# A change to a kernel

A Trainium2 kernel in raw Bass. Each change is traced through the code before it is run; then its result is given, and at the end why.

## The inputs

From the reference program:

~~~python
D_MODEL = 1024
BATCH = 1
SEQ = 256
DEPTH = 2
HEAD_DIM = 64
ATTN_HEADS = 8
ATTN_WIDTH = ATTN_HEADS * HEAD_DIM
GLA_HEADS = 4
GLA_DK = 64
GLA_DV = 128
GLA_K_WIDTH = GLA_HEADS * GLA_DK
GLA_V_WIDTH = GLA_HEADS * GLA_DV
GLA_GATE_RANK = 16
GLA_TAU = 16.0
GLA_CHUNK = 64
MIX_WIDTH = ATTN_WIDTH + GLA_V_WIDTH
IN_WIDTH = 3 * ATTN_WIDTH + 2 * GLA_K_WIDTH + 2 * GLA_V_WIDTH + GLA_GATE_RANK
D_FF = -(-8 * D_MODEL // (3 * 256)) * 256
ROPE_THETA = 500000.0
ROPE_DIM = HEAD_DIM // 4
DILATED_PATTERNS = ((128, 1), (512, 4), (2048, 16))
N_PATTERNS = len(DILATED_PATTERNS)
N_KEYS = DILATED_PATTERNS[0][0] // DILATED_PATTERNS[0][1] + 1
Q_BLOCK = 128
RMS_EPS = 1e-6
F32 = jnp.float32
DEPTH_2 = 1
N_HEADS_FOX = 8
N_HEADS_MOBA = 8
FOX_WIDTH = N_HEADS_FOX * HEAD_DIM
MOBA_WIDTH = N_HEADS_MOBA * HEAD_DIM
MIX_WIDTH_2 = FOX_WIDTH + MOBA_WIDTH
IN_WIDTH_2 = 3 * FOX_WIDTH + 3 * MOBA_WIDTH + N_HEADS_FOX
MOBA_BLOCK = 256
MOBA_TOPK = 3
MOBA_Q_CHUNK = 64
TOP_K = 4
def setup_inputs(seed=0):
    out = dict(first_inputs(seed))
    for name, value in second_inputs(seed + 1).items():
        if name != "x":
            out[name + "_2"] = value
    return out
def setup_inputs(seed=0):
    import zlib
    import numpy as np
    out = dict(_drawn_inputs(seed))
    spreads = {}
    factors = {'b_ada_2': 4.525,
     'g_pre_mix_2': 6.004,
     'g_post_mix_2': 5.861,
     'b_forget_2': 8.0,
     'rel_bias_2': 3.91,
     'g_pre_ffn_2': 2.726,
     'g_post_ffn_2': 8.0,
     'b_router_2': 6.478,
     'b_gate_up_2': 8.0,
     'b_down_2': 52.876}
    for name, (base, spread) in spreads.items():
        noise = np.random.default_rng([zlib.crc32(name.encode()), seed]).standard_normal(out[name].shape)
        drawn = base * np.exp(spread * noise) if base else spread * noise
        out[name] = jnp.asarray(drawn.astype(out[name].dtype))
    for name, factor in factors.items():
        out[name] = (out[name] * factor).astype(out[name].dtype)
    return out
~~~

## The kernel

This version passes the check below. Parts that the changes do not touch are left out, as marked.

~~~python
# ... lines 1 to 3 stand in the diff
from concourse import mybir
P = 128
S = 256
T = S // P
D = 1024
KD = D // P
L = 2
HD = 64
AH = 8
# ... lines 13 to 19 left out
NE, TOPK = 32, 4
SLOTS = 64
PARTS = S // SLOTS
FIRST = 1
MIXED = -(-(NE + FIRST * (PARTS - 1)) // 2)
SAME = S * TOPK // (SLOTS + 1)
LEAD = (NE - SAME) // 2
LEADS = 3, LEAD - 1
# ... lines 28 to 33 stand in the diff
ROPE = 16
THETA = 500000.0
BUCKETS, MAXDIST = 32, 128
ALIGN = 32
BANK = 512
SLOT = 4096
DENSE_SLOTS = 3
# ... lines 41 to 43 left out
DN_BLOCKS = 3
# ... lines 45 to 50 left out
ADA_STEPS = 3 * D // ADA_W * KD
# ... lines 52 to 61 left out
for _name, _n in (("ident", P), ("before", P), ("before_pair", P), ("iota", LISTED), ("over", 1), ("upto_full", 1),
# ... lines 63 to 70 left out
def constants():
    c = {k: np.zeros((P, b - a), np.float32) for k, (a, b) in CONST.items()}
    i = np.arange(P)
    c["ident"][i, i] = 1
    half = ROPE // 2
    for h in range(0, P, HD):
        for d in range(half):
            c["rotate"][h + d + half, h + d] = -1
            c["rotate"][h + d, h + d + half] = 1
    c["upto"][:] = i[:, None] <= i[None, :]
    c["before"][:] = i[:, None] < i[None, :]
    c["flip"][i, P - 1 - i] = 1
    inv = np.float32(THETA) ** (-(np.arange(half, dtype=np.float32) * np.float32(2)) / np.float32(ROPE))
# ... lines 84 to 110 left out
    part, e, never = i // NE, i % NE, 4.0 * S
# ... lines 112 to 114 left out
    order = part // 2 * NE + e
# ... lines 116 to 119 left out
    for h in range(2):
        c["bias_to"][i // NE % 2 == h, h * SLOTS:(h + 1) * SLOTS] = 1
# ... lines 122 to 124 left out
PER = dict(
# ... lines 126 to 132 left out
    gla_diff=LEVELS, gla_abs=LEVELS, gla_decay=LEVELS, gla_qe=LEVELS, gla_ke=LEVELS,
    gla_scores=LEVELS + 1, gla_merged=LEVELS + 1, gla_done=1, gla_square=1, zeros_set=1,
    mix_done=OUT_CHUNKS + 1, dn_done=DN_CHUNKS + 1, gu_done=GU_CHUNKS, silu_done=GU_CHUNKS, act_done=GU_CHUNKS,
    ht_coarse=2, ht_fine=2 + T, w_coarse=len(IN_SPLIT) + 1 + GU_CHUNKS + DN_CHUNKS,
    w_fine=len(IN_SPLIT) + 1 + GU_CHUNKS + DN_CHUNKS, hidden_t=GU_CHUNKS,
    hidden_coarse=GU_CHUNKS, hidden_fine=GU_CHUNKS,
    c_silu=1, ada_used=ADA_STEPS, ada_mod=2, ada_rows=1, ada_cols=1,
# ... lines 140 to 146 stand in the diff
EARLY, DEALT = (2, 1), (5, 3, 3, 2, 3, 2, 2, 1)
assert sum(EARLY) + DEALT[0] == KD and sum(DEALT[1:4]) == KD and sum(DEALT[4:]) == KD
MIX_AT, MIX_TILE = (1, OUT_CHUNKS + 1), (OUT_CHUNKS, OUT_CHUNKS + 1)
DN_TAIL = DN_CHUNKS - 2
DN_AT, DN_TILE = [n + 1 + (n >= DN_TAIL) for n in range(DN_CHUNKS)], (DN_TAIL + 1, DN_CHUNKS + 1)
PRE_MIX, ATTN, GLA, POST_MIX, PRE_FFN, POST_FFN = range(6)
IN_ORDER_2 = (0, 1, 2, 3, 5, 4)
USED_2 = [("q_proj", L, 1), ("k_proj", L, 1), ("v_proj", L, 1), ("q_proj", L, 2), ("v_proj", L, 2)]
EXPERT_SLOT, SPARE_SLOT = (0, 1, 3, 4, 2, 5), (RING, RING + 1)
EXPERT_SLOTS = RING + len(SPARE_SLOT)
FIRST_UP, FIRST_DOWN = ((3, 4, 2, 5), (0, 1, 3, 4)), ((SPARE_SLOT[0], 2), (SPARE_SLOT[1], 5))
FIRST_LOADS = [sum(s == n for pair in FIRST_UP + FIRST_DOWN for s in pair) for n in range(EXPERT_SLOTS)]
EXPERT_RING = (0, 1, 3, 4, SPARE_SLOT[0], 2, SPARE_SLOT[1], 5)
def expert_slots():
    at, filled, groups, plan = 0, list(FIRST_LOADS), [[0] * EXPERT_SLOTS for _ in LEADS], {}
    def take(slots):
        out = []
        for s in slots:
# ... lines 165 to 167 left out
    for m in range(1, LEAD + 1):
        if m in LEADS:
            slots = [EXPERT_RING[(at + n) % EXPERT_SLOTS] for n in range(CHUNKS_SAME)]
            plan["single", LEADS.index(m)] = [(s, filled[s], tuple(g[s] for g in groups)) for s in slots]
            for s in slots:
# ... lines 173 to 175 left out
        plan["mixed", m] = take([EXPERT_RING[(at + n % ring) % EXPERT_SLOTS] for n in range(CHUNKS_MIXED)])
        at += CHUNKS_MIXED
    return plan
EXPERT_PLAN = expert_slots()
# ... lines 180 to 189 left out
def program(nc, A, const, out):
    ctx = ExitStack()
    with ctx:
# ... lines 193 to 198 left out
        def pb(name):
            return ctx.enter_context(nc.psum_tensor(name, [P, 2, BANK], F32))
        X = sb("X", [P, T, D])
        XN = sb("XN", [P, T, D])
# ... lines 203 to 213 left out
        POSTG = sb("POSTG", [P, 2, D])
# ... lines 215 to 220 left out
        eps, half = sb("eps", [P, 8]), sb("half", [P, 8])
# ... lines 222 to 225 left out
        PA, PB, PC, PD = (pb(n) for n in ("PA", "PB", "PC", "PD"))
# ... lines 227 to 229 left out
        ident = k_("ident")
# ... lines 231 to 234 left out
        gl = lambda a, n: gla[:, a:a + n]
        V = [ar(5120, AW), gl(6656, AW)]
        GKT = gl(0, 512).rearrange("p (a s) -> p a s", a=2)
        GQ, GB, DIFF, EDEC = (gl(1024 + 512 * n, 512).rearrange("p (a s) -> p a s", a=2) for n in range(4))
        LA = EDEC
        QE = gl(3072, 1024).rearrange("p (u a s) -> p u a s", u=2, a=2)
        KE = ring[:, 5, 1024:2048].rearrange("p (u a s) -> p u a s", u=2, a=2)
        GV, GRS = (gl(4096 + 1024 * n, 1024).rearrange("p (t n) -> p t n", t=T) for n in (0, 1))
        MERGED = ring[:, 5, 0:T * GH * P].rearrange("p (t h n) -> p t h n", t=T, h=GH)
        ACROSS = gl(6144, 512).rearrange("p (h n) -> p h n", h=GH)
# ... lines 245 to 249 left out
        INC_LAYER = [half_rows(ring_r[:, 5, 2 * D:3 * D]), ACTC[:, 4 * D // S:5 * D // S, :]]
        INC_BLOCK = [ACTC[:, 2 * D // S:3 * D // S, :], ACTC[:, 4 * D // S:5 * D // S, :]]
        GROWS = ring[0:NROWS, RING - 1, 0:P]
        OUTC, OUTF = ACTC[:, KD:2 * KD, :], ACTF[:, 0:KD, :]
        SG = gl(FB * S, 2 * P * T).rearrange("p (t n) -> p t n", t=T)
        HID = gl(FB * S + 2 * P * T, 4 * P * T).rearrange("p (u t n) -> p u t n", u=2, t=T)
        ADAB = prob[:, :, :].rearrange("p a n -> p (a n)").rearrange("p (u n) -> p u n", u=ADA_BUFFERS)
        ASUM = ring[:, 5, 0:3 * D]
        JUNK = [gl(FB * S, D), prob[:, :, :].rearrange("p a n -> p (a n)")[:, 0:D]]
        MINMAX, SUM, RSUM = (soft[:, n, :] for n in range(3))
        QF, KF, VF = (ar(0, 1024).rearrange("p (b s) -> p b s", s=S), ar(1024, 1024).rearrange("p (b s) -> p b s", s=S),
                      [ar(3072 + AW * t, AW) for t in range(T)])
        r5 = lambda a, n: ring[:, 5, a:a + n]
        GATES = [r5(3 * D, D), r5(2 * D, D)]
        QB, KB, VB = (r5(0, 1024).rearrange("p (b s) -> p b s", s=S), r5(1024, 1024).rearrange("p (b s) -> p b s", s=S),
                      [r5(3072 + AW * t, AW) for t in range(T)])
        BIAS_B = gl(0, AH * 3 * P).rearrange("p (h n) -> p h n", h=AH)
        BIAS_F = gl(AH * 3 * P, AH * 3 * P).rearrange("p (h n) -> p h n", h=AH)
        FLIPPED = BIAS_F
        ADAROWS = gl(0, 2 * D)
        WF = sb("WF", [P, KD, AH])
        WR = sb("WR", [P, KD, NE])
        REL = sb("REL", [BUCKETS + 1, AH])
        DIST = gla[0:AH, 2 * D:2 * D + 2 * S]
# ... lines 274 to 277 left out
        brow = sb("brow", [P, NE + AH])
        LF = sb("LF", [P, 3, T, AH])
        ROWS = XN[:, :, :].rearrange("p t (c r i) -> p t c r i", r=UP_ROWS, i=P)
# ... lines 281 to 283 left out
        YP = POSTG[:, 0, :]
        WT = ar(0, S)
        SELG = ar(256, S).rearrange("p (t e n) -> p t e n", t=T, e=2)
        WG = ar(512, S).rearrange("p (t e n) -> p t e n", t=T, e=2)
        arena_slot = ar(FB * S - SLOT, SLOT)
        expert_slot = [ring[:, s, :] for s in range(RING)] + [consts_slot[:, :], arena_slot]
        BIASES = gl(0, D)
# ... lines 291 to 297 stand in the diff
        RK = gl(6432, T * P).rearrange("p (t n) -> p t n", t=T)
        GATE = gl(6688, T * P).rearrange("p (t n) -> p t n", t=T)
        PERM = gl(6944, LISTED)
        FLAGS, PLACES = gl(7016, 2), gl(7018, 4)
        NPAIRS, FIRST_FULL = gl(7120, 3), gl(7124, 2)
        PAIRF = gl(7024, MIXED)
        OTHER = gl(7048, LISTED)
        LISTS = 4 + LISTED
        rt = gl(4 * D, T * (5 * NE + 32 + P)).rearrange("p (t n) -> p t n", t=T)
        LOG = lambda t: rt[:, t, 0:NE]
        HOT = lambda t: rt[:, t, NE:5 * NE].rearrange("p (j e) -> p j e", j=TOPK)
        TOP = lambda t: rt[:, t, 5 * NE:5 * NE + 8]
        TOPF = lambda t: rt[:, t, 5 * NE + 8:5 * NE + 8 + TOPK]
        PROBS = lambda t: rt[:, t, 5 * NE + 16:5 * NE + 16 + TOPK]
        TSUM = lambda t, n: rt[:, t, 5 * NE + 24 + n:5 * NE + 25 + n]
        MASK = lambda t: rt[:, t, 5 * NE + 32:5 * NE + 32 + P]
# ... lines 314 to 316 left out
        S_ = {}
# ... lines 318 to 320 left out
        for name in (*PER, *PERG, "chunk_used"):
# ... lines 322 to 324 left out
        (rel_ready, small_loaded, dist_done, dist_copied, dist_stored, flipped_loaded, flipped_done, bias_b_ready,
# ... lines 326 to 328 left out
         items_ready, gated_rows, bias_coarse, bias_chosen) = (sem(n) for n in (
# ... lines 330 to 333 left out
             "parted_t zeroed_parted perm_ready items_done items_ready gated_rows bias_coarse bias_chosen").split())
        wfull = [sem(f"weights_loaded_{s}") for s in range(DENSE_SLOTS)]
        afull = [sem(f"ada_loaded_{s}") for s in range(ADA_BUFFERS)]
        ident_loaded, const_loaded, x_loaded, gains_loaded, narrow_loaded = (
            sem(n) for n in ("ident_loaded", "const_loaded", "x_loaded", "gains_loaded", "narrow_loaded"))
# ... lines 339 to 343 left out
        def pair_(name, G, k):
            return S_[name], G * PERG[name] + k
# ... lines 346 to 353 left out
        def split(l, k):
            width = SLOT
            if k < OUT:
                i, to = (IN_SPLIT_2 if l is L else IN_SPLIT)[k], DENSE_SLOTS + k % 2
            elif k == OUT:
                i, to = IN_CHUNKS + OUT_CHUNKS - 1, DENSE_SLOTS + 1
            else:
                n = k - GU
                i, to = IN_CHUNKS + OUT_CHUNKS + n, DENSE_SLOTS + n % 2
                if k >= DN:
                    width = min(DN_BLOCKS, FB - DN_BLOCKS * (k - DN)) * D
# ... lines 365 to 367 left out
        def gate_up_bank(i):
            return PC if i == 0 else (PD, PA)[i % 2]
        def st(row, ev, a, b):
            return stat[:, row, 8 * ev + a:8 * ev + b]
        def attention(h):
            n = h % AH
            q, k, val, bias, pair = (QF, KF, VF, BIAS_F, PC) if h < AH else (QB, KB, VB, BIAS_B, PB)
# ... lines 375 to 398 left out
        def _(sp):
# ... lines 400 to 443 left out
            def used(n):
# ... lines 445 to 460 left out
            def load_mixed(m, others, behind):
                G, start = m + others, m * CHUNKS_MIXED + others * CHUNKS_SAME
                slots = [s for s, _, _ in EXPERT_PLAN["mixed", m if isinstance(m, int) else LEAD]]
# ... lines 464 to 472 left out
            def load_one(h, lead, group):
                G, start = h + lead, lead * CHUNKS_MIXED + h * CHUNKS_SAME
                slots = [s for s, _, _ in EXPERT_PLAN["single", group]]
# ... lines 476 to 497 left out
        def _(pool):
            steps = [0]
            def inverse_rms(l, ev, a, b, squares, ready):
# ... lines 501 to 505 left out
                nc.gpsimd.tensor_tensor(st(2, ev, a, b), st(1, ev, a, b), half[:, a:b], ALU.pow).then_inc(ready, 1)
# ... lines 507 to 512 left out
            nc.gpsimd.memset(half[:, :], -0.5).then_inc(filled, 1)
# ... lines 514 to 518 left out
            with pool.Fori(0, L) as l:
# ... lines 520 to 539 left out
                pool.dma_start(POSTG[:, 0, :], row("mix_post_norm").broadcast_to((P, D))).then_inc(S_["post_gains"], 16)
                pool.dma_start(POSTG[:, 1, :], row("ffn_post_norm").broadcast_to((P, D))).then_inc(S_["post_gains"], 16)
# ... lines 542 to 553 left out
            pool.dma_start(WF[:, :, :], A["w_in_2"][0, :, IN_CHUNKS * BANK:].rearrange("(c p) n -> p c n", p=P)) \
                .then_inc(narrow_loaded, 16)
            pool.dma_start(WR[:, :, :], A["w_router_2"][0].rearrange("(c p) n -> p c n", p=P)).then_inc(narrow_loaded, 16)
            steps[0] = T
            for n in range(2):
                pool.dma_start(ADAROWS[:, n * D:(n + 1) * D], A["b_ada_2"][0:1, (3 * n + 2) * D:(3 * n + 3) * D]
                               .broadcast_to((P, D))).then_inc(ada_rows_loaded, 16)
            pool.dma_start(POSTG[:, 0, :], A["g_post_mix_2"].broadcast_to((P, D))).then_inc(gates_loaded, 16)
            pool.dma_start(POSTG[:, 1, :], A["g_post_ffn_2"].broadcast_to((P, D))).then_inc(gates_loaded, 16)
# ... lines 563 to 576 left out
            pool.dma_start(BD, A["b_down_2"][0]).then_inc(narrow_loaded, 16)
            norms(L, 1, POST_FFN, None)
        @block.scalar
        def _(act):
# ... lines 581 to 587 left out
            def square(src, t, ev, done):
                A_(JUNK[t], src, ACT.Square, scale=D ** -0.5, accum_out=st(0, ev, t, t + 1)).then_inc(S_[done], 1)
# ... lines 590 to 607 left out
            def fill_ht(l, n, halves=range(2)):
                for half in halves:
                    act.wait_ge(*upto(("transposed_a", "transposed_b")[half], l, n + 1))
# ... lines 611 to 623 left out
            def coarse(l, k):
# ... lines 625 to 631 left out
                A_(to, w, ACT.Copy).then_inc(S_["w_coarse"], 1)
# ... lines 633 to 650 left out
            def decay(l, n):
# ... lines 652 to 657 left out
                A_(EDEC[:, :, :], DIFF[:, :, :], ACT.Exp, scale=-1.0 / TAU).then_inc(S_["gla_decay"], 1)
# ... lines 659 to 662 left out
            act.dma_start(brow[:, 0:NE], A["b_router_2"].broadcast_to((P, NE))).then_inc(small_loaded, 16)
            act.dma_start(brow[:, NE:NE + AH], A["b_forget_2"].broadcast_to((P, AH))).then_inc(small_loaded, 16)
            with act.Fori(0, L) as l:
# ... lines 666 to 669 left out
                A_(QRAW.rearrange("p b s -> p (b s)"), banks(PC), ACT.Copy).then_inc(S_["q_raw"], 1)
# ... lines 671 to 676 left out
                A_(KRAW.rearrange("p b s -> p (b s)"), banks(PA), ACT.Copy).then_inc(S_["k_raw"], 1)
                act.wait_ge(*upto("gv_proj", l, 1))
                A_(GV[:, 0, :], PC[:, 0, :], ACT.Copy).then_inc(S_["gv_ready"], 1)
# ... lines 680 to 684 left out
                A_(DIFF[:, :, :], DIFF[:, :, :], ACT.Exp, scale=-1.0).then_inc(S_["z_step"], 1)
                act.wait_ge(*upto("z_step", l, 2))
                A_(DIFF[:, :, :], DIFF[:, :, :], ACT.Ln, bias=1.0).then_inc(S_["z_step"], 1)
# ... lines 688 to 691 left out
                A_(GKT.rearrange("p a s -> p (a s)"), PB[:, 1, :], ACT.Copy).then_inc(S_["gqk_ready"], 1)
                for h in range(AH):
# ... lines 694 to 700 left out
                    A_(prob[:, 2 + h % 2, :], PA[:, 0, 0:3 * P], ACT.Copy).then_inc(S_["probs_ready"], 1)
                    if h == 0:
                        act.wait_ge(*upto("gv_proj", l, 2))
                        A_(GV[:, 1, :], PA[:, 1, :], ACT.Copy).then_inc(S_["gv_ready"], 1)
                    if h == 3:
                        act.wait_ge(*upto("gr_proj", l, 1))
                        A_(GRS[:, 0, :], PA[:, 1, :], ACT.Copy).then_inc(S_["gr_ready"], 1)
# ... lines 708 to 716 left out
                A_(ar(1024, 1024), banks(PD), ACT.Square, scale=GDV ** -0.5).then_inc(S_["gla_square"], 1)
# ... lines 718 to 740 left out
                A_(modc[:, bass.ds(l, 1), :], PC[:, 0:1, 0:2 * KD], ACT.Copy).then_inc(S_["ada_cols"], 1)
# ... lines 742 to 744 left out
            def take(pair, done, n, q, k, val):
                if q is not None:
                    act.wait_ge(*upto("q_proj", L, n))
                    A_(q.rearrange("p b s -> p (b s)"), banks(pair), ACT.Copy, scale=-SCALE).then_inc(S_["q_ready"], 1)
                elif k is not None:
                    act.wait_ge(*upto("k_proj", L, n))
                    A_(k.rearrange("p b s -> p (b s)"), banks(pair), ACT.Copy).then_inc(S_["k_ready"], 1)
                else:
                    act.wait_ge(*upto("v_proj", L, n))
                    for t in range(T):
                        last = A_(val[t], pair[:, t, :], ACT.Copy)
                    last.then_inc(S_["v_ready"], 1)
            def take_flipped(n):
                act.wait_ge(flipped_done, n + 1)
                act.wait_ge(gates_biased, 1)
                A_(BIAS_B.rearrange("p h n -> p (h n)")[:, n * D:(n + 1) * D], banks(PD), ACT.Copy).then_inc(bias_b_ready, 1)
            take(PC, "q_proj", 1, QF, None, None)
# ... lines 762 to 764 left out
            A_(LF[:, 1], LF[:, 1], ACT.Exp, scale=-1.0).then_inc(forget_step, 1)
            act.wait_ge(forget_step, 2)
            A_(LF[:, 1], LF[:, 1], ACT.Ln, bias=1.0).then_inc(forget_step, 1)
            act.wait_ge(dist_done, 1)
            A_(DIST, PD[0:AH, 0, :], ACT.Copy).then_inc(dist_copied, 1)
            take(PA, "k_proj", 1, None, KF, None)
            take_flipped(0)
            take(PC, "v_proj", 1, None, None, VF)
# ... lines 773 to 777 left out
            take(PC, "v_proj", 2, None, None, VB)
            def take_half(b):
                act.wait_ge(*upto("k_proj", L, 2 + b))
                A_(KB[:, 2 * b:2 * b + 2, :].rearrange("p b s -> p (b s)"), PA[:, b, :], ACT.Copy).then_inc(S_["k_ready"], 1)
# ... lines 782 to 787 left out
            for h in range(2 * AH):
# ... lines 789 to 793 left out
                A_(prob[:, 2 + h % 2, :], PA[:, h % 2, 0:3 * P], ACT.Copy).then_inc(S_["probs_ready"], 1)
# ... lines 795 to 797 left out
            for t in range(T):
                act.wait_ge(*upto(("transposed_a", "transposed_b")[t], L, 4))
                A_(ROWS[:, t], banks((PC, PD)[t]).rearrange("p (c i r) -> p c r i", i=P, r=UP_ROWS), ACT.Copy)                     .then_inc(S_["ht_act"], 1)
            act.wait_ge(top_ready, 1)
            for t in range(T):
                last = A_(PROBS(t), TOP(t)[:, 0:TOPK], ACT.Exp, bias=TSUM(t, 0), accum_out=TSUM(t, 1))
            last.then_inc(top_exp, 1)
            act.wait_ge(*upto("ht_act", L, 4 + 2 * T))
            for t in range(T):
                last = A_(banks((PC, PD)[t]).rearrange("p (c n) -> p c n", n=P), times(ident, 1, KD), ACT.Copy, scale=0.0)
            last.then_inc(zeroed_parted, 1)
            act.wait_ge(parted_t, 1)
            A_(PARTED.rearrange("p u s -> p (u s)"), PB[:, 1, :], ACT.Copy).then_inc(zeroed_parted, 1)
# ... lines 811 to 832 stand in the diff
        @block.vector
        def _(dve):
            v = nc.vector
            steps = [0]
            def then(l, ins):
                ins.then_inc(S_["dve_step"], 1)
                steps[0] += 1
# ... lines 840 to 843 left out
            def fill_rows(l, t):
                dve.wait_ge(*upto(("transposed_a", "transposed_b")[t], l, 3))
                for c in range(KD // 2, KD):
                    rows, src = slice(t * P, (t + 1) * P), (PA, PB)[t][:, 1, (c - KD // 2) * P:(c - KD // 2 + 1) * P]
                    if l is not L:
                        last = v.tensor_scalar(HTC[:, c, rows], src, GC[:, 2 * KD + c:2 * KD + c + 1], None, ALU.mult)
                    else:
                        last = v.tensor_scalar(HT[:, c, rows], src, cols[:, 2, c:c + 1], cols[:, 3, c:c + 1], ALU.mult, ALU.add)
                last.then_inc(S_["ht_dve"], 1)
            def fill_fine(l, t):
                dve.wait_ge(*upto("ht_dve", l, 4 + t + 1))
                dve.wait_ge(*upto("ht_act", l, 4 + t + 1))
                for c in range(KD):
                    at = slice((c % 4) * P, (c % 4 + 1) * P)
                    last = v.scalar_tensor_tensor(HTF[:, t, c, :], (PA, PB)[t][:, c // 4, at],
                                                  GC[:, 2 * KD + c:2 * KD + c + 1], HTC[:, c, t * P:(t + 1) * P],
                                                  ALU.mult, ALU.subtract)
                last.then_inc(S_["ht_fine"], 1)
            def residual(l, n, post, pre):
                for t in range(T):
                    if t == 0 and l is not L:
                        dve.wait_ge(*upto("post_gains", l, 32))
                    dve.wait_ge(*upto("sq_post", l, T * n + t + 1))
                    then(l, v.tensor_tensor(XN[:, t, :], banks((PC, PD)[t]), POSTG[:, n, :], ALU.mult))
# ... lines 868 to 871 left out
                    v.scalar_tensor_tensor(X[:, t, :], XN[:, t, :], st(2, post, t, t + 1), X[:, t, :], ALU.mult, ALU.add) \
                        .then_inc(S_["x_ready"], 1)
                    if behind and l is not L:
                        fill_fine(l, t - 1)
                    if pre is not None:
                        normed(l, n + 1, pre, t)
            def fill_ht(l, n, halves=range(2)):
                for half in halves:
                    dve.wait_ge(*upto(("transposed_a", "transposed_b")[half], l, n + 1))
                    if half == 0 and l is not L:
                        dve.wait_ge(*upto("gains_ready", l, 1))
                    for b in range(2):
                        c, src = 4 * half + 2 + b, (PA, PB)[half][:, 1, b * S:(b + 1) * S]
                        if l is not L:
# ... lines 886 to 889 left out
                        else:
                            last = v.tensor_scalar(HT[:, c, :], src, cols[:, n, c:c + 1], cols[:, n + 1, c:c + 1],
                                                   ALU.mult, ALU.add)
                    last.then_inc(S_["ht_dve"], 1)
            def rows_fine(l, n, rest, parts):
                dve.wait_ge(*upto("ht_coarse", l, n + 1))
                for half, rounding in enumerate(parts):
                    rows = slice(half * KD // len(parts), (half + 1) * KD // len(parts))
                    last = v.tensor_tensor(rest[:, rows, :], HT[:, rows, :], rounding, ALU.subtract)
                last.then_inc(S_["ht_fine"], 1)
            def fine(l, k):
                _, w, rest, rounding = split(l, k)
                dve.wait_ge(*upto("w_coarse", l, k + 1))
                v.tensor_tensor(rest, w, rounding, ALU.subtract).then_inc(S_["w_fine"], 1)
# ... lines 904 to 914 left out
            def hidden_fine(l, i):
                dve.wait_ge(*upto("hidden_coarse", l, i + 1))
                two = slice(2 * i, 2 * i + 2)
                v.tensor_tensor(ACTF[:, two, :].rearrange("p f s -> p (f s)"), PB[:, i % 2, :], ACTC[:, two, :].rearrange("p f s -> p (f s)"),
                                ALU.subtract).then_inc(S_["hidden_fine"], 1)
            def rope(l, raw, rot, cos, sin, tmp, add, ready):
# ... lines 921 to 928 left out
                add().then_inc(S_[ready], 1)
# ... lines 930 to 983 left out
            v.tensor_copy(gain_all[:, :], PD[:, 0, 0:NROWS]).then_inc(gains_kept, 1)
# ... lines 985 to 988 left out
            with dve.Fori(0, L) as l:
# ... lines 990 to 1028 left out
                attended(0, PC, 0).then_inc(S_["attn_out"], 1)
# ... lines 1030 to 1035 left out
                v.tensor_reduce(st(0, GLA, 0, T * GH), ar(1024, 1024).rearrange("p (g n) -> p g n", n=GDV), X_AXIS,
                                ALU.add).then_inc(S_["sq_gla"], 1)
# ... lines 1038 to 1070 left out
                v.tensor_copy(ring[:, 5, bass.ds(3 * D - l * D, D)], banks(PA)).then_inc(S_["ada_rows"], 1)
# ... lines 1072 to 1101 left out
            v.tensor_tensor(LF[:, 0], PB[:, 0, 0:T * AH].rearrange("p (t h) -> p t h", t=T),
                            times(brow[:, NE:NE + AH], 1, T), ALU.add).then_inc(forget_in, 1)
            dve.wait_ge(forget_step, 3)
            then(L, v.tensor_scalar(LF[:, 0], LF[:, 0], 0.0, None, ALU.min))
            v.tensor_tensor(LF[:, 0], LF[:, 0], LF[:, 1], ALU.subtract).then_inc(log_forget, 1)
# ... lines 1107 to 1136 left out
            def select(G, slot_of, gate_of):
# ... lines 1138 to 1140 left out
                last.then_inc(S_["selected"], 1)
                dve.wait_ge(*pair_("selected", G, 1))
                for t in range(T):
                    last = v.tensor_tensor(WG[:, t], SELG[:, t], times(gate_of(t), 2, SLOTS), ALU.mult)
                last.then_inc(S_["sel_ready"], 1)
# ... lines 1146 to 1166 left out
            for t in range(T):
                last = v.tensor_copy(MASK(t)[:, NE:P].rearrange("p (r e) -> p r e", e=NE), times(MASK(t)[:, 0:NE], 1, PARTS - 1))
            last.then_inc(mask_ready, 1)
            def flags():
                dve.wait_ge(mask_ready, 1)
                dve.wait_ge(router_counts, 2)
                count = PA[:, 0, 2 * NE:2 * NE + 1]
# ... lines 1174 to 1176 left out
                for t in range(T):
                    last = v.scalar_tensor_tensor(RK[:, t, 0:NE], PA[:, 0, t * NE:(t + 1) * NE], 1.0, MASK(t)[:, 0:NE], ALU.add, ALU.mult)
                then(L, last)
                for t in range(T):
                    for r in range(1, PARTS):
                        last = v.tensor_scalar(RK[:, t, r * NE:(r + 1) * NE], RK[:, t, 0:NE], float(-r * SLOTS), None, ALU.add)
# ... lines 1183 to 1192 left out
            for t in range(T):
                last = v.tensor_tensor(HOT(t), HOT(t), times(PROBS(t), 2, NE), ALU.mult)
            then(L, last)
            for t in range(T):
                last = v.tensor_reduce(GATE[:, t, 0:NE], HOT(t).rearrange("p j e -> p e j"), X_AXIS, ALU.add)
            then(L, last)
            for t in range(T):
                last = v.tensor_copy(GATE[:, t, NE:P].rearrange("p (r e) -> p r e", e=NE), times(GATE[:, t, 0:NE], 1, PARTS - 1))
# ... lines 1201 to 1204 left out
            v.tensor_tensor(PLACES[:, 1:2], PLACES[:, 1:2], k_("odd"), ALU.add)
            then(L, v.tensor_scalar(PAIRF[:, 1:SAME], k_("iota")[:, 1:SAME], 4.0, PLACES[:, 3:4], ALU.mult, ALU.is_lt))
            then(L, v.tensor_reduce(NPAIRS[:, 1:2], PAIRF[:, 0:SAME], X_AXIS, ALU.add))
            v.tensor_scalar(FIRST_FULL[:, 0:1], NPAIRS[:, 1:2], 2.0, None, ALU.mult)
            v.tensor_scalar(FIRST_FULL[:, 1:2], NPAIRS[:, 1:2], 2.0, 2.0 * LEADS[0], ALU.mult, ALU.add)
            then(L, v.tensor_scalar(OTHER[:, 4:5], PLACES[:, 3:4], 0.5, NPAIRS[:, 1:2], ALU.mult, ALU.subtract))
# ... lines 1211 to 1215 left out
            v.tensor_tensor(PLACES[:, 1:2], PLACES[:, 1:2], OTHER[:, 2:3], ALU.add)
            then(L, v.tensor_tensor(PLACES[:, 0:1], PLACES[:, 0:1], OTHER[:, 0:1], ALU.add))
            then(L, v.tensor_tensor(PLACES[:, 0:1], PLACES[:, 0:1], OTHER[:, 3:4], ALU.add))
            v.tensor_scalar(PERM, k_("iota"), PLACES[:, 0:1], FLAGS[:, 0:1], ALU.is_equal, ALU.mult)
            then(L, v.tensor_scalar(OTHER, k_("iota"), PLACES[:, 1:2], FLAGS[:, 1:2], ALU.is_equal, ALU.mult))
            v.tensor_tensor(PERM, PERM, OTHER, ALU.add).then_inc(perm_ready, 1)
            then(L, v.tensor_scalar(PAIRF, k_("pairs"), PLACES[:, 2:3], None, ALU.is_lt))
            then(L, v.tensor_reduce(NPAIRS[:, 0:1], PAIRF, X_AXIS, ALU.add))
# ... lines 1224 to 1229 left out
            def take_rows(G):
                dve.wait_ge(*pair_("gathered", G, 2))
                v.tensor_copy(XT[:, KD // 2:KD, :].rearrange("p c n -> p (c n)"), PB[:, 1, :]).then_inc(S_["xt_dve"], 1)
            dve.wait_ge(items_ready, 1)
            select(0, lambda t: SLOT_OF[:, t, 0:2], lambda t: GATE_OF[:, t, 0:2])
            mixed, same, late = pair_counts(dve)
            def select_biases(G):
                for x in range(2):
# ... lines 1238 to 1259 stand in the diff
                        select(G + 1, lambda t: SLOT_OF[:, t, bass.ds(2 * G + 2, 2)], lambda t: GATE_OF[:, t, bass.ds(2 * G + 2, 2)])
                take_rows(G + 1)
                dve.wait_ge(S_["chunk_used"], used)
                v.tensor_copy(YP[:, BANK:D], PB[:, 0, :]).then_inc(S_["yp_dve"], 1)
                select_biases(G + 1)
            with dve.Fori(0, LEADS[0]) as m:
                items_pair(m, m * CHUNKS_MIXED + CHUNKS_MIXED)
            with dve.Fori(0, same) as h:
                items_pair(h + LEADS[0], h * CHUNKS_SAME + (LEADS[0] * CHUNKS_MIXED + CHUNKS_SAME))
            with dve.Fori(*LEADS) as m:
                items_pair(m + same, m * CHUNKS_MIXED + same * CHUNKS_SAME + CHUNKS_MIXED)
            with dve.Fori(0, late) as h:
                items_pair(h + same + LEADS[1], (h + same) * CHUNKS_SAME + (LEADS[1] * CHUNKS_MIXED + CHUNKS_SAME))
            with dve.Fori(LEADS[1], mixed) as m:
                items_pair(m + same + late, m * CHUNKS_MIXED + (same + late) * CHUNKS_SAME + CHUNKS_MIXED)
            residual(L, 1, POST_FFN, None)
        @block.tensor
        def _(pe):
            mm = nc.tensor.matmul
            def keep_busy(bank, n):
                for _ in range(n):
                    mm(bank[:, 0:S], ident, K[:, 0:S], start=True, stop=True)
# ... lines 1282 to 1292 left out
            def transpose(t, c):
                pair, b = (PA, c) if c < KD // 2 else (PB, c - KD // 2)
                return nc.tensor.transpose(pair[:, b // 2, (b % 2) * S + t * P:(b % 2) * S + (t + 1) * P],
                                           XN[:, t, c * P:(c + 1) * P], ident)
            def transpose_mixed(l, half):
                if half == 0 and l is not L:
                    pe.wait_ge(*upto("gr_ready", l, 2))
                pe.wait_ge(*upto("mixed_ready", l, half + 1))
                for t in range(T):
                    for c in range(half * KD // 2, (half + 1) * KD // 2):
                        last = transpose(t, c)
                last.then_inc(S_[("transposed_a", "transposed_b")[half]], 1)
            def transpose_rows(l, t):
                pe.wait_ge(*upto("pre_ready", l, T + t + 1))
                for c in range(KD):
                    last = nc.tensor.transpose((PA, PB)[t][:, c // 4, (c % 4) * P:(c % 4 + 1) * P],
                                               XN[:, t, c * P:(c + 1) * P], ident)
# ... lines 1310 to 1314 left out
            def project_t(l, i, pair, done, blocks=range(4)):
                w = weights(l, i)
                w = w.rearrange("p (c n) -> p c n", n=BANK)
                for b in blocks:
# ... lines 1319 to 1440 left out
            nc.tensor.transpose(PD[:, 0, 0:NROWS], GROWS, ident[0:NROWS, 0:NROWS]).then_inc(gains_t, 1)
            pe.wait_ge(filled, 2)
            with pe.Fori(0, L) as l:
# ... lines 1444 to 1520 left out
                tail, one, both = DN_BLOCKS * DN_TAIL, ((0,), (1,)), range(T)
# ... lines 1522 to 1567 left out
            pe.wait_ge(narrow_loaded, 32)
# ... lines 1569 to 1574 left out
            mm(PD[0:AH, 0, :], REL[:, :], k_("bucket", BUCKETS + 1), start=True, stop=True).then_inc(dist_done, 1)
# ... lines 1576 to 1583 left out
            project_split(L, 0, PC, "v_proj")
# ... lines 1585 to 1589 left out
            project_split(L, 1, PC, "v_proj")
            pe.wait_ge(bias_b_ready, 3)
            pe.wait_ge(forget_cum, 1)
            for h in range(AH):
                row = (PD, PB)[h // 4][:, h % 4 // 2, (h % 2) * S:(h % 2 + 1) * S]
# ... lines 1595 to 1618 left out
            for t in range(T):
# ... lines 1620 to 1624 left out
                for c in range(KD):
                    last = mm(PA[:, 0, t * NE:(t + 1) * NE], HT[:, c, t * P:(t + 1) * P], WR[:, c, :], start=c == 0,
# ... lines 1627 to 1629 left out
            for t in range(T):
                for c in range(KD):
                    last = nc.tensor.transpose(banks((PC, PD)[t])[:, c * P:(c + 1) * P], HT[:, c, t * P:(t + 1) * P], ident)
# ... lines 1633 to 1635 left out
            mm(PA[:, 0, 0:NE], k_("before"), MASK(0)[:, 0:NE], start=True, stop=True)
            mm(PA[:, 0, NE:2 * NE], ones[:, :], MASK(0)[:, 0:NE], start=True, stop=False)
            mm(PA[:, 0, NE:2 * NE], k_("before"), MASK(1)[:, 0:NE], start=False, stop=True)
            for t in range(T):
                last = mm(PA[:, 0, 2 * NE:2 * NE + 1], MASK(t), ones[:, 0:1], start=t == 0, stop=t == T - 1)
            last.then_inc(router_counts, 1)
            pe.wait_ge(flags_ready, 1)
            mm(PB[:, 0, 0:1], k_("before"), FLAGS[:, 0:1], start=True, stop=True)
            mm(PB[:, 0, 1:2], k_("before_pair"), FLAGS[:, 1:2], start=True, stop=True)
            mm(PB[:, 0, 2:4], ones[:, :], FLAGS, start=True, stop=True).then_inc(router_counts, 1)
            pe.wait_ge(routed, 1)
            keep_busy(PA[:, 1, :], 3)
            pe.wait_ge(gated_rows, 1)
            for t in range(T):
# ... lines 1650 to 1663 stand in the diff
            pe.wait_ge(zeroed_parted, 2)
            pe.wait_ge(perm_ready, 1)
            for u in range(2):
                for t in range(T):
                    mm(PB[:, 0, LISTS + (T * u + t) * LISTED:LISTS + (T * u + t + 1) * LISTED], PARTED[:, u, t * P:(t + 1) * P], PERM,
                       start=True, stop=True)
            mm(PB[:, 0, 4:4 + LISTED], k_("expert").broadcast_to((P, P)), PERM, start=True, stop=True).then_inc(items_done, 1)
            def gate_up_chunk(x, k, slot, loaded):
                pe.wait_ge(efull[slot], loaded)
                for c in (2 * k, 2 * k + 1):
                    for u in range(2):
                        for h in range(2):
                            at = (c % 2) * 2 * D + (2 * u + h) * BANK
                            last = mm((PA, PB)[x][h * SLOTS:(h + 1) * SLOTS, u, :], XT[:, c, x * SLOTS:(x + 1) * SLOTS],
                                      expert_slot[slot][:, at:at + BANK], start=c == 0, stop=c == KD - 1)
                return last
            def gate_up_bias(G, x):
                pe.wait_ge(bias_chosen, G * 2 + x + 1)
                for u in range(2):
# ... lines 1683 to 1688 stand in the diff
                        pe.wait_ge(*pair_("wt_ready", G, 1))
# ... lines 1690 to 1695 stand in the diff
                    for x in range(2):
                        if k == 0 and x == 1:
                            pe.wait_ge(*pair_("wt_ready", G, 1))
                        last = gate_up_chunk(x, k, slots[k], loaded[k])
                        if k == 3 and x == 0:
# ... lines 1701 to 1707 stand in the diff
                                  expert_slot[slots[q][x]][:, j * D + n * BANK:j * D + (n + 1) * BANK],
# ... lines 1709 to 1714 stand in the diff
                        for j in range(4):
                            for n in range(2):
                                last = product(q, j, n)
                    else:
                        for n in range(2):
                            for j in range(4):
# ... lines 1721 to 1733 stand in the diff
                for t in range(T):
# ... lines 1735 to 1744 stand in the diff
                    pe.wait_ge(*pair_(("yp_act", "yp_dve")[n], G, 1))
                    for t in range(T):
                        last = mm((PC, PD)[t][:, n, :], WT[:, t * P:(t + 1) * P], YP[:, n * BANK:(n + 1) * BANK], start=False,
                                  stop=True, skip_group_check=True)
                        if n == 1:
# ... lines 1750 to 1761 stand in the diff
                    if single:
                        value = value + count * 16
                return value
# ... lines 1765 to 1789 stand in the diff
                mixed_pair(m, same, (same,))
            with pe.Fori(0, late) as h:
                same_pair(h, same + LEADS[1], 1, (same,))
            for m in range(LEADS[1], LEAD):
                mixed_pair(m, same + late, (same, late))
            with pe.Fori(LEAD, mixed) as m:
                mixed_pair(m, same + late, (same, late))
# ... lines 1797 to 1800 left out
def kernel(**inputs):
    import concourse.bacc as bacc
    from concourse.bass_utils import run_bass_kernel_spmd
# ... lines 1804 to 1811 left out
    out = nc.dram_tensor("out", (1, S, D), F32, kind="ExternalOutput").ap()
    program(nc, A, const, out)
    return run_bass_kernel_spmd(nc, [arrays], core_ids=[0]).results[0]["out"]
~~~

## The check

Each version is built for the chip and then run in the instruction-level simulator with its race detector on. The run must end, and the outputs must be finite and agree with the reference within bounds. A version can fail by a data race, a semaphore race, a deadlock, NaN or inf, wrong values, a read of memory that it has not written, or a refusal by the build. The simulator fills memory that was never written with NaN and refuses most reads of bytes that still belong to an earlier tile.

## Change 1, to the kernel above

~~~diff
--- before.py
+++ after.py
@@ -1,3 +1,4 @@
+import math
 from contextlib import ExitStack
 import concourse.bass as bass
 import numpy as np
@@ -28,6 +29,7 @@
 LISTED = 2 * (MIXED + SAME + 1)
 UP_ROWS, DOWN_ROWS = 2, 4
 LIMIT, ALPHA = 7.0, 1.702
+SIG_LIMIT = 1 / (1 + math.exp(-ALPHA * LIMIT))
 EPS = 1e-6
 SCALE = HD ** -0.5
 OFF = 1e30
@@ -140,7 +142,7 @@
     dve_step=12, pool_step=2 + 4 * T,
 )
 PERG = dict(
-    sel_ready=1, selected=1, gathered=2, xt_act=1, xt_dve=1, wt_t=1, wt_ready=1, gu_ready=2, gu_drained=2, clipped=2,
+    sel_ready=1, selected=1, gathered=2, xt_act=1, xt_dve=1, wt_t=1, wt_ready=1, gu_ready=2, gu_drained=2,
     sig_ready=2, gated=2, actv_ready=2, act_t=2, att_ready=2, dn_half=1, yp_act=1, yp_dve=1, combined=T,
 )
 CHUNKS_MIXED, CHUNKS_SAME = 12, 6
@@ -291,7 +293,7 @@
         BIAS = ACTF[:, D // S:2 * D // S, :].rearrange("p f s -> p (f s)")
         BIAS_OF = [ACTF[:, 2 * D // S + n, 0:P] for n in (0, 1)]
         EXPERT_OF = ar(5 * S, LISTED)
-        XG, XL, SIG, ACTV = (gl(4 * D + BANK * n, BANK) for n in range(4))
+        XL, GATED, SIG, ACTV = (gl(4 * D + BANK * n, BANK) for n in range(4))
         BD = prob[0:NE, 0:3, :].rearrange("p a n -> p (a n)")[:, 0:D]
         PARTED = ar(768, 2 * S).rearrange("p (u s) -> p u s", u=2)
         SLOT_OF, GATE_OF = (gl(6144 + T * LISTED * n, T * LISTED).rearrange("p (t n) -> p t n", t=T) for n in (0, 1))
@@ -811,22 +813,24 @@
             def take_rows(G):
                 act.wait_ge(*pair_("gathered", G, 1))
                 A_(XT[:, 0:KD // 2, :].rearrange("p c n -> p (c n)"), PA[:, 1, :], ACT.Copy).then_inc(S_["xt_act"], 1)
+            take_rows(0)
             act.wait_ge(biases_loaded, 16 * PARTS)
-            A_(BIAS, BIASES, ACT.Copy).then_inc(bias_coarse, 1)
-            take_rows(0)
+            A_(BIAS[:, 0:BANK], BIASES[:, 0:BANK], ACT.Copy)
+            A_(BIAS[:, BANK:D], BIASES[:, BANK:D], ACT.Identity, bias=1.0).then_inc(bias_coarse, 1)
             mixed, same, late = pair_counts(act)
             with act.Fori(0, mixed + same + late) as G:
                 act.wait_ge(*pair_("wt_t", G, 1))
                 A_(WT, PB[:, 1, 0:S], ACT.Copy).then_inc(S_["wt_ready"], 1)
                 for x in range(2):
-                    act.wait_ge(*pair_("clipped", G, x + 1))
-                    A_(SIG, XG, ACT.Sigmoid, scale=ALPHA).then_inc(S_["sig_ready"], 1)
-                for x in range(2):
+                    act.wait_ge(*pair_("gu_ready", G, x + 1))
+                    if x:
+                        act.wait_ge(*pair_("actv_ready", G, 1))
+                    A_(SIG, (PA, PB)[x][:, 0, :], ACT.Sigmoid, scale=ALPHA).then_inc(S_["sig_ready"], 1)
+                    if x:
+                        take_rows(G + 1)
                     act.wait_ge(*pair_("act_t", G, x + 1))
                     A_(ATT[x], (PA, PB)[x][:, 0, :].rearrange("p (j h n) -> p j h n", j=4, n=SLOTS), ACT.Copy) \
                         .then_inc(S_["att_ready"], 1)
-                    if x == 0:
-                        take_rows(G + 1)
                 act.wait_ge(*pair_("dn_half", G, 1))
                 A_(YP[:, 0:BANK], PA[:, 0, :], ACT.Copy).then_inc(S_["yp_act"], 1)
             norms(L, 1, [pair_("combined", mixed + same + late, t + 1) for t in range(T)], POST_FFN, None)
@@ -1238,22 +1242,22 @@
                     v.scalar_tensor_tensor(BIAS_OF[x], k_("expert").broadcast_to((P, P)), EXPERT_OF[:, bass.ds(2 * G + x, 1)], k_("bias_to"),
                                            ALU.is_equal, ALU.mult).then_inc(bias_chosen, 1)
             half = slice(P // 2, P)
+            take_rows(0)
             dve.wait_ge(bias_coarse, 1)
-            v.tensor_tensor(BIAS[half, :], BIASES[half, :], BIAS[half, :], ALU.subtract)
+            v.tensor_tensor(BIAS[half, 0:BANK], BIASES[half, 0:BANK], BIAS[half, 0:BANK], ALU.subtract)
+            v.scalar_tensor_tensor(BIAS[half, BANK:D], BIASES[half, BANK:D], 1.0, BIAS[half, BANK:D], ALU.add, ALU.subtract)
             select_biases(0)
-            take_rows(0)
             def items_pair(G, used):
                 for x in range(2):
                     dve.wait_ge(*pair_("gu_ready", G, x + 1))
-                    v.tensor_scalar(XG, (PA, PB)[x][:, 0, :], LIMIT, None, ALU.min).then_inc(S_["clipped"], 1)
-                    v.tensor_scalar(XL, (PA, PB)[x][:, 1, :], -LIMIT, LIMIT, ALU.max, ALU.min).then_inc(S_["gu_drained"], 1)
+                    v.tensor_scalar(XL, (PA, PB)[x][:, 1, :], 1 - LIMIT, 1 + LIMIT, ALU.max, ALU.min).then_inc(S_["gu_drained"], 1)
                     dve.wait_ge(*pair_("gu_drained", G, x + 1))
-                    v.scalar_tensor_tensor(XL, XL, 1.0, XG, ALU.add, ALU.mult).then_inc(S_["gated"], 1)
                     dve.wait_ge(*pair_("sig_ready", G, x + 1))
+                    v.scalar_tensor_tensor(GATED, (PA, PB)[x][:, 0, :], LIMIT, XL, ALU.min, ALU.mult).then_inc(S_["gated"], 1)
                     dve.wait_ge(*pair_("gated", G, x + 1))
                     if x:
                         dve.wait_ge(*pair_("act_t", G, 1))
-                    v.tensor_tensor(ACTV, XL, SIG, ALU.mult).then_inc(S_["actv_ready"], 1)
+                    v.scalar_tensor_tensor(ACTV, SIG, SIG_LIMIT, GATED, ALU.min, ALU.mult).then_inc(S_["actv_ready"], 1)
                     dve.wait_ge(*pair_("actv_ready", G, x + 1))
                     if x == 0:
                         dve.wait_ge(*pair_("wt_t", G, 1))
@@ -1650,14 +1654,13 @@
                 nc.tensor.transpose(PB[:, 1, t * P:(t + 1) * P], RK[:, t, :], ident)
                 last = nc.tensor.transpose(PB[:, 1, S + t * P:S + (t + 1) * P], GATE[:, t, :], ident)
             last.then_inc(parted_t, 1)
-            def gather(G, halves):
-                pe.wait_ge(*pair_("sel_ready", G, 1))
-                for q in halves:
-                    for c in range(KD // 2):
-                        d = KD // 2 * q + c
-                        for t in range(T):
-                            last = mm((PA, PB)[q][:, 1, c * P:(c + 1) * P], ROWS[:, t, d // UP_ROWS, d % UP_ROWS, :],
-                                      SELG[:, t].rearrange("p e n -> p (e n)"), start=t == 0, stop=t == T - 1)
+            def gather(q, blocks=range(KD // 2)):
+                for c in blocks:
+                    d = KD // 2 * q + c
+                    for t in range(T):
+                        last = mm((PA, PB)[q][:, 1, c * P:(c + 1) * P], ROWS[:, t, d // UP_ROWS, d % UP_ROWS, :],
+                                  SELG[:, t].rearrange("p e n -> p (e n)"), start=t == 0, stop=t == T - 1)
+                if c == KD // 2 - 1:
                     last.then_inc(S_["gathered"], 1)
             pe.wait_ge(*upto("ht_act", L, 4 + 2 * T))
             keep_busy(PA[:, 1, :], 4)
@@ -1683,6 +1686,12 @@
                     last = mm((PA, PB)[x][:, u, :], BIAS_OF[x], BIAS[:, u * BANK:(u + 1) * BANK], start=False,
                               stop=True, skip_group_check=True)
                 last.then_inc(S_["gu_ready"], 1)
+            def transpose_gated(G, x):
+                pe.wait_ge(*pair_("actv_ready", G, x + 1))
+                for j in range(DOWN_ROWS):
+                    last = nc.tensor.transpose((PA, PB)[x][:, 0, j * P:(j + 1) * P],
+                                               ACTV.rearrange("a (p r) -> a r p", r=DOWN_ROWS)[:, j, :], ident)
+                last.then_inc(S_["act_t"], 1)
             def two_experts(G, slots, loaded):
                 for x in range(2):
                     if x == 1:
@@ -1690,6 +1699,8 @@
                     for k in range(4):
                         last = gate_up_chunk(x, k, slots[4 * x + k], loaded[4 * x + k])
                         last.then_inc(S_["chunk_used"], 1)
+                        if x == 1 and k == 1:
+                            transpose_gated(G, 0)
                     gate_up_bias(G, x)
             def one_expert(G, slots, loaded):
                 for k in range(4):
@@ -1701,7 +1712,8 @@
                             gate_up_bias(G, 0)
                     last.then_inc(S_["chunk_used"], 1)
                 gate_up_bias(G, 1)
-            def down(slots, loaded, *used):
+                transpose_gated(G, 0)
+            def down(slots, loaded, used, between=None):
                 def product(q, j, n):
                     for x in range(2):
                         last = mm((PA, PB)[n][x * SLOTS:(x + 1) * SLOTS, 0, :], ATT[x][:, j, q, :],
@@ -1709,6 +1721,8 @@
                                   start=q + j == 0, stop=q + j == 4)
                     return last
                 for q in range(2):
+                    if q and between is not None:
+                        between()
                     for x in range(2):
                         pe.wait_ge(efull[slots[q][x]], loaded[q][x])
                     if q == 0:
@@ -1721,13 +1735,7 @@
                                 last = product(q, j, n)
                             if n == 0:
                                 last.then_inc(S_["dn_half"], 1)
-                    last.then_inc(*used[q])
-            def transpose_gated(G, x):
-                pe.wait_ge(*pair_("actv_ready", G, x + 1))
-                for j in range(DOWN_ROWS):
-                    last = nc.tensor.transpose((PA, PB)[x][:, 0, j * P:(j + 1) * P],
-                                               ACTV.rearrange("a (p r) -> a r p", r=DOWN_ROWS)[:, j, :], ident)
-                last.then_inc(S_["act_t"], 1)
+                    last.then_inc(S_["chunk_used"], used)
             def items_pair(G, gate_ups, ups, downs):
                 pe.wait_ge(*pair_("xt_act", G, 1))
                 pe.wait_ge(*pair_("xt_dve", G, 1))
@@ -1735,10 +1743,12 @@
                     last = nc.tensor.transpose(PB[:, 1, t * P:(t + 1) * P], WG[:, t].rearrange("p e n -> p (e n)"), ident)
                 last.then_inc(S_["wt_t"], 1)
                 gate_ups(G, *ups)
-                transpose_gated(G, 0)
-                gather(G + 1, (0,))
+                pe.wait_ge(*pair_("sel_ready", G + 1, 1))
+                gather(0)
+                pe.wait_ge(*pair_("gu_drained", G, 2))
+                gather(1, range(1))
                 transpose_gated(G, 1)
-                gather(G + 1, (1,))
+                gather(1, range(1, KD // 2))
                 pe.wait_ge(*pair_("att_ready", G, 2))
                 down(*downs)
                 for n in range(2):
@@ -1750,12 +1760,14 @@
                             last.then_inc(S_["combined"], 1)
             pe.wait_ge(zeroed_parted, 1)
             keep_busy(PA[:, 1, :], 4)
-            gather(0, range(2))
+            pe.wait_ge(*pair_("sel_ready", 0, 1))
+            gather(0)
+            gather(1)
             def first_pair():
-                up, used = FIRST_UP[0] + FIRST_UP[1], S_["chunk_used"]
+                up = FIRST_UP[0] + FIRST_UP[1]
                 ups = (up, [16 * up[:n + 1].count(s) for n, s in enumerate(up)])
                 downs = [[16 * FIRST_LOADS[s] for s in pair] for pair in FIRST_DOWN]
-                items_pair(0, two_experts, ups, (FIRST_DOWN, downs, (used, 2), (used, 2)))
+                items_pair(0, two_experts, ups, (FIRST_DOWN, downs, 2))
             def loaded(chunk, fills, counts):
                 value = 16 * chunk[1] + fills
                 for single, count in zip(chunk[2], counts):
@@ -1765,25 +1777,26 @@
             def down_pairs(slots, values, x_of):
                 return ([[slots[4 + q]] * 2 for q in range(2)], [[values[4 + q]] * 2 for q in range(2)]) if x_of == 1 else \
                     ([slots[8 + 2 * q:10 + 2 * q] for q in range(2)], [values[8 + 2 * q:10 + 2 * q] for q in range(2)])
-            def mixed_pair(m, others, counts):
-                used, tail = S_["chunk_used"], not isinstance(m, int)
+            def mixed_pair(m, others, counts, between=None):
+                tail = not isinstance(m, int)
                 plan = EXPERT_PLAN["mixed", LEAD if tail else m]
                 fills = (m - LEAD) * 32 if tail else 0
                 slots, values = [s for s, _, _ in plan], [loaded(chunk, fills, counts) for chunk in plan]
-                items_pair(m + others, two_experts, (slots, values), (*down_pairs(slots, values, 2), (used, 2), (used, 2)))
+                items_pair(m + others, two_experts, (slots, values), (*down_pairs(slots, values, 2), 2, between))
             mixed, same, late = pair_counts(pe)
             def same_pair(h, before, group, counts):
-                used, plan = S_["chunk_used"], EXPERT_PLAN["single", group]
+                plan = EXPERT_PLAN["single", group]
                 slots, values = [s for s, _, _ in plan], [loaded(chunk, h * 16 + 16, counts) for chunk in plan]
-                items_pair(h + before, one_expert, (slots, values), (*down_pairs(slots, values, 1), (used, 1), (used, 1)))
+                items_pair(h + before, one_expert, (slots, values), (*down_pairs(slots, values, 1), 1))
             first_pair()
+            def down_biases():
+                pe.wait_ge(narrow_loaded, 48)
+                for t in range(T):
+                    for n in range(2):
+                        mm((PC, PD)[t][:, n, :], PARTED[0:NE, 1, t * P:(t + 1) * P], BD[:, n * BANK:(n + 1) * BANK], start=False,
+                           stop=True, skip_group_check=True)
             for m in range(1, LEADS[0]):
-                mixed_pair(m, 0, ())
-            pe.wait_ge(narrow_loaded, 48)
-            for t in range(T):
-                for n in range(2):
-                    mm((PC, PD)[t][:, n, :], PARTED[0:NE, 1, t * P:(t + 1) * P], BD[:, n * BANK:(n + 1) * BANK], start=False,
-                       stop=True, skip_group_check=True)
+                mixed_pair(m, 0, (), down_biases if m == 1 else None)
             with pe.Fori(0, same) as h:
                 same_pair(h, LEADS[0], 0, ())
             for m in range(*LEADS):
~~~

### Trace

1. The hunks in order:
- `math` is imported and `SIG_LIMIT` added.
- `clipped` leaves `PERG`.
- `gl(4 * D ...)` is renamed to XL, GATED, SIG, ACTV.
- ScalarE runs `take_rows(0)` before the biases, writes BIAS in two halves (the second with +1), takes the sigmoid from PSUM bank 0, and moves `take_rows(G + 1)`.
- VectorE gets a new clip, product and final product, and `take_rows(0)` moves.
- `gather` takes blocks and loses its wait.
- `transpose_gated(G, 0)` moves into the gate-up functions.
- `down` takes one count and `between`.
- `items_pair` waits for `sel_ready` and `gu_drained`.
- Down biases run inside pair 1.

2. Does the arithmetic survive? Bank 1 now holds up+1, since BIAS columns 512 to 1023 carry it. Clipping to `1 - LIMIT, 1 + LIMIT`, or -6 to 8, equals clip(up, -7, 7)+1. Sigmoid is monotone, so `min(SIG, SIG_LIMIT)` equals sigmoid(1.702·min(gate, 7)). `GATED` is min(gate, 7)·(up+1). The product is the same as before.

3. Is the +1 counted once? Partitions 0 to 63 hold coarse = rounded(b+1). Partitions 64 to 127 become (b+1) - coarse through `1.0, ... ALU.add, ALU.subtract`. The one-hot `BIAS_OF` sums one coarse and one fine row per slot, giving b+1.

4. Is BIAS ordered? The first ScalarE half has no increment; the second has `bias_coarse`. The Trainium skill states that the ScalarE queue is strict FIFO, so the increment on the later instruction covers the former. VectorE waits `bias_coarse` before subtracting. PE waits `bias_chosen`, incremented by later VectorE instructions. `take_rows(0)` needs only `gathered`, and PE's `gather(0)`, `gather(1)` need `sel_ready` of pair 0, issued by VectorE before its `take_rows(0)`. The printed lines form no cycle. XT's address is in left-out lines.

5. Operands: GATED reads one PSUM input and one SBUF input. The skill allows VectorE one PSUM tensor input. ACTV reads SIG and GATED from partition 0, and BIAS and BIASES both start at partition 64, so no quadrant mismatch. `bias=1.0` is already used by the Ln activations. Identity is a filler function in the table sets.

6. Do two engines meet on a bank? Pair G, x=0: VectorE reads PA bank 1 for XL while ScalarE reads PA bank 0 for SIG, which are different banks. GATED reads PA bank 0 only after `sig_ready` 2G+1. PE meanwhile writes PB for x=1. `transpose_gated(G, 0)` writes PA bank 0 after `actv_ready` 2G+1, later than both reads. For x=1 the same holds on PB, with `actv_ready` 2G+2.

7. Gathers: `gather(0)` writes PA bank 1. Its last reader is XL of x=0, before `actv_ready` 2G+1, which PE has already waited for. `gather(1, range(1))` writes PB bank 1 after `gu_drained` 2G+2, so XL of x=1 is done; VectorE then reads PB bank 0 only. Transposes go to PB bank 0, then c=1..3 finish PB bank 1. The increment fires only at c=3, so `gathered` rises by 2 per pair: 2 after pair 0's own gather, 4 during trip 0.

8. Could XT be overwritten early? ScalarE writes `XT[:, 0:KD // 2]` after `gathered` 2(G+1)+1, and the gather comes after all gate-up matmuls of G. The skill has matmuls complete in program order, so those reads are over. VectorE's half follows `gathered` 2(G+1)+2.

9. SBUF reuse: SIG of x=1 is written after `actv_ready` 2G+1. SIG of the next pair follows `act_t` 2G+2, itself after `actv_ready` 2G+2. XL of x=1 follows the VectorE wait on `gated` and `actv_ready`. ACTV of x=1 waits `act_t` 2G+1. ATT[0] of pair G+1 waits for `act_t`, behind `down` of G on PE. XL and GATED fall on columns 4096 to 5119, the same place as XG and XL, and first use is again behind `gu_ready` 1.

10. Does trip G=0 deadlock? PE finishes x=0 and increments `gu_ready` to 1; ScalarE takes SIG, VectorE takes XL, GATED and ACTV (`actv_ready` 1). PE, after chunks 0 and 1 of x=1, transposes (`act_t` 1). ScalarE copies ATT[0] and waits `gu_ready` 2. VectorE meanwhile runs `select(1)`, whose `wt_t` is already raised. PE ends x=1, waits `sel_ready` 2, gathers; ScalarE issues SIG before `take_rows(1)`, so `actv_ready` 2 does not depend on the later wait. VectorE's `act_t` 1 is satisfied. `act_t` 2 releases ATT[1], and `att_ready` 2 releases `down`.

11. A same-expert trip: `gate_up_bias(G, 0)` comes at k=3, x=0, `gate_up_bias(G, 1)` at the end, then `transpose_gated(G, 0)`. SIG for x=1 waits `actv_ready` 2G+1, which needs no PE step beyond the first bias. It closes. In the last trip `sel_ready` of G+1 still comes from the unconditional `select(G + 1, ...)`, within `LISTED`, which counts one extra pair.

12. Counts: a mixed pair makes 8 + 2·2 = 12 `chunk_used` increments, a same pair 4 + 2·1 = 6, matching 12 and 6. VectorE's YP read stays behind the total. The tuples fit `down(slots, loaded, used, between=None)`: three items from the first and same pairs, four from the mixed.

13. Down biases now run at q=1 of pair 1, after `narrow_loaded` 48. They write PC and PD with `start=False`, while the open `down` groups are in PA and PB bank 0. No `start` clears either side. PARTED's gate half was ready at `zeroed_parted` 2. The matmuls run once, since only m == 1 passes the function. The BD DMA's preceding pool waits are left out; nothing printed ties them to pair 2.

14. Forecast: the riskiest new access is GATED's VectorE read of bank 0 beside ScalarE's sigmoid on it, closed by `dve.wait_ge(*pair_("sig_ready", G, x + 1))` standing before it. The early gather into PB bank 1 is closed by the `gu_drained` wait. The remaining doubt is left-out aliases of XT and the pool waits before BD. A pass is expected.

Verdict before the run: it passes the check (chance of passing: 86 in 100).

### Result

The version passed the check. It also gave the right result on a Trainium2 chip.

## Why change 1 passed

A near version failed with a data race:

~~~text
PsumBankConflict: PSUM bank conflict (core 0): DVE READ(PA) and the earlier Activation READ(PA) both use PSUM bank 0, partitions 0-31, and nothing orders them: the earlier instruction is Activation instruction #377 and engine DVE is only synchronized with Activation instructions through #375.
Prior Instruction I-2743 : ACT Activation wait:S[gu_ready]>=R[Activation_tmp_2740] out=[dt.float32@gla_set+5120:[[7168, 128], [1, 512]]] in=[dt.float32@PA_set:[[1024, 128], [1, 512]], 0, 1.702, 0] func=ActivationFunctionType.Sigmoid  update:S[sig_ready]++1
[cut]
~~~

From that version to this one:

~~~diff
--- before.py
+++ after.py
@@ -1253,6 +1253,6 @@
                     v.tensor_scalar(XL, (PA, PB)[x][:, 1, :], 1 - LIMIT, 1 + LIMIT, ALU.max, ALU.min).then_inc(S_["gu_drained"], 1)
                     dve.wait_ge(*pair_("gu_drained", G, x + 1))
+                    dve.wait_ge(*pair_("sig_ready", G, x + 1))
                     v.scalar_tensor_tensor(GATED, (PA, PB)[x][:, 0, :], LIMIT, XL, ALU.min, ALU.mult).then_inc(S_["gated"], 1)
-                    dve.wait_ge(*pair_("sig_ready", G, x + 1))
                     dve.wait_ge(*pair_("gated", G, x + 1))
                     if x:
~~~

The easiest place to break was bank 0 of `(PA, PB)[x]`, which now has two readers on different engines. ScalarE takes `SIG` from it, and VectorE takes `GATED` through `scalar_tensor_tensor(GATED, (PA, PB)[x][:, 0, :], ...)`. Both are released by the same `gu_ready` value.

The rule is in the Trainium skill's PSUM page: two engines may not access one bank and quadrant together, two reads included. `dve.wait_ge(*pair_("sig_ready", G, x + 1))` now stands before `GATED`, and `sig_ready` is incremented by the sigmoid itself, so its read has ended.

The near version had that wait one line later, which ordered `ACTV`'s use of `SIG` but left the bank read free. Its message names the earlier access I-2743, a Sigmoid with scale 1.702 reading PA and writing `gla_set+5120`, which is `SIG`. The VectorE instruction is cut. It is likely `GATED`, since `XL` reads bank 1.

Before the change, only VectorE read bank 0 at this stage. ScalarE took the sigmoid from `XG` in SBUF after `clipped`.

Elsewhere, `gu_drained` 2G+2 holds PE off PB bank 1 until `XL` has read it. `actv_ready` precedes each transpose into bank 0.

The trace in hindsight. The forecast was right. Step 6 decided it: it placed `GATED` after `sig_ready` 2G+1, and step 14 named that same access as the riskiest, which is the pair the near version's message shows colliding. Steps 7, 9, 10 and 12 recount correctly, with `gathered` at 2 and then 4, columns 4096 to 5119, and 12 and 6 increments per pair. Steps 4 and 13 left the address of `XT` and the pool waits before the `BD` load to left-out lines; the pass and the right chip result show no fault there in the runs made.

To carry over. When a change makes a second engine read a PSUM bank directly instead of an SBUF copy, check that a wait on one reader's completion stands before the other reader, not merely before the first use of that reader's result.
